# A change to a kernel

A Trainium2 kernel in raw Bass. Each change is traced through the code before it is run; then its result is given, and at the end why.

## The inputs

From the reference program:

~~~python
D_MODEL = 1024
BATCH = 1
SEQ = 512
DEPTH = 2
CHUNK = 64
Q_BLOCK = 128
EPS = 1e-6
SSD_HEAD_DIM = 64
SSD_WIDTH = D_MODEL // 2
SSD_HEADS = SSD_WIDTH // SSD_HEAD_DIM
SSD_GROUPS = 2
SSD_STATE = 64
CONV_WIDTH = 4
XBC_WIDTH = SSD_WIDTH + 2 * SSD_GROUPS * SSD_STATE
POOL_WINDOWS = (2, 4, 8, 16)
POOL_GROUPS = len(POOL_WINDOWS)
POOL_WIDTH = D_MODEL // 4
POOL_GROUP_DIM = POOL_WIDTH // POOL_GROUPS
SB_HEAD_DIM = 64
SB_WIDTH = D_MODEL // 4
SB_HEADS = SB_WIDTH // SB_HEAD_DIM
MIX_WIDTH = SSD_WIDTH + POOL_WIDTH + SB_WIDTH
IN_WIDTH = SSD_WIDTH + XBC_WIDTH + SSD_HEADS + POOL_WIDTH + 3 * SB_WIDTH
PEER_HEADS = 8
PEER_TOPK = 16
N_KEYS = 128
N_EXPERTS = N_KEYS * N_KEYS
PEER_QDIM = 256
PEER_HALF = PEER_QDIM // 2
PEER_BLOCK = 128
kernel_name = "hybrid_ssd_pool_stickbreak_peer"
_drawn_inputs = setup_inputs
def setup_inputs(seed: int = 0):
    key = jax.random.key(seed)
    ks = jax.random.split(key, 22)
    L, D = DEPTH, D_MODEL
    f32 = jnp.float32
    nrm = jax.random.normal
    dt0 = jnp.exp(jax.random.uniform(ks[9], (L, SSD_HEADS), f32,
                                     float(np.log(1e-3)), float(np.log(1e-1))))
    return {
        'x': nrm(ks[0], (BATCH, SEQ, D), f32),
        'c': nrm(ks[1], (BATCH, D), f32),
        'ada_w': nrm(ks[2], (L, D, 6 * D), f32) * (0.5 * D ** -0.5),
        'ada_b': nrm(ks[3], (L, 6 * D), f32) * 0.01,
        'mix_norm_g': 1.0 + 0.05 * nrm(ks[4], (L, D), f32),
        'ffn_norm_g': 1.0 + 0.05 * nrm(ks[5], (L, D), f32),
        'w_in': nrm(ks[6], (L, D, IN_WIDTH), f32) * D ** -0.5,
        'conv_w': nrm(ks[7], (L, CONV_WIDTH, XBC_WIDTH), f32) * CONV_WIDTH ** -0.5,
        'conv_b': nrm(ks[8], (L, XBC_WIDTH), f32) * 0.01,
        'dt_bias': dt0 + jnp.log(-jnp.expm1(-dt0)),
        'a_log': jnp.log(jax.random.uniform(ks[10], (L, SSD_HEADS), f32, 1.0, 16.0)),
        'd_skip': 1.0 + 0.05 * nrm(ks[11], (L, SSD_HEADS), f32),
        'ssd_norm_g': 1.0 + 0.05 * nrm(ks[12], (L, SSD_WIDTH), f32),
        'pool_w': nrm(ks[13], (L, POOL_GROUPS, POOL_GROUP_DIM, POOL_GROUP_DIM), f32) * POOL_GROUP_DIM ** -0.5,
        'pool_scale': 1.0 + 0.1 * nrm(ks[14], (L, POOL_WIDTH), f32),
        'w_out': nrm(ks[15], (L, MIX_WIDTH, D), f32) * MIX_WIDTH ** -0.5,
        'peer_wq': nrm(ks[16], (L, D, PEER_HEADS * PEER_QDIM), f32) * D ** -0.5,
        'peer_keys': nrm(ks[17], (L, PEER_HEADS, 2, N_KEYS, PEER_HALF), f32) * PEER_HALF ** -0.5,
        'peer_u': nrm(ks[18], (L, N_EXPERTS, D), f32) * D ** -0.5,
        'peer_v': nrm(ks[19], (L, N_EXPERTS, D), f32),
        'final_norm_g': 1.0 + 0.05 * nrm(ks[20], (D,), f32),
    }
def setup_inputs(seed=0):
    import zlib
    import numpy as np
    out = dict(_drawn_inputs(seed))
    spreads = {}
    factors = {'conv_b': 3.489}
    for name, (base, spread) in spreads.items():
        noise = np.random.default_rng([zlib.crc32(name.encode()), seed]).standard_normal(out[name].shape)
        drawn = base * np.exp(spread * noise) if base else spread * noise
        out[name] = jnp.asarray(drawn.astype(out[name].dtype))
    for name, factor in factors.items():
        out[name] = (out[name] * factor).astype(out[name].dtype)
    return out
~~~

## The kernel

This version passes the check below. Parts that the changes do not touch are left out, as marked.

~~~python
from contextlib import ExitStack
import concourse.bass as bass
from concourse import mybir
F32 = mybir.dt.float32
F32R = mybir.dt.float32r
U32 = mybir.dt.uint32
ALU = mybir.AluOpType
ACT = mybir.ActivationFunctionType
AX = mybir.AxisListType
P = 128
LAYERS = 2
D = 1024
KT = D // P
T = 512
NT = T // P
EPS = 1e-6
HEADS = 8
# ... lines 18 to 25 left out
N_Q = 16
N_KEYS = 128
OUT0 = N_IN
WQ0 = OUT0 + N_OUT
U0 = WQ0 + N_Q
# ... lines 31 to 34 left out
PAD = 16
PJW = PAD + T
ADA_SETS = 3
ADA_COLS = 2 * D
ADA_GROUPS = ADA_COLS // T
# ... lines 40 to 42 left out
FIRST_ADA = (0, 2, 1, 4, 3, 6, 5, 7)
assert sorted(FIRST_ADA) == list(range(KT))
SEGS = 16
PH = 8
# ... lines 47 to 94 stand in the diff
          ("w_dt", KT * HEADS), ("pool_w", 2 * P)]
PCOL = {}
_c = 0
for _n, _w in PARAMS:
    PCOL[_n] = (_c, _w)
# ... lines 100 to 104 left out
assert [c for n in range(N_Q - 1) for c in chunks_of(n)] == list(range(GAP_ADA, ADA_CHUNKS))
# ... lines 106 to 112 left out
class Steps:
    def __init__(self, eng, sem, settled=None):
        self.eng, self.sem, self.settled, self.n = eng, sem, settled, 0
    def settle(self):
        self.eng.sem_inc(self.settled, 1)
    def mark(self, ins):
        ins.then_inc(self.sem, 1)
        self.n += 1
        return self.n
    def link(self, ins):
        ins.then_inc(self.sem, 1)
        self.n += 1
        self.eng.wait_ge(self.sem, self.n)
def build(nc, xT, cT, final_g, adaw, wst, params, keysT, u_0, u_1, v_0, v_1, g_dram, a_dram, outT):
    u_rows, v_rows = (u_0, u_1), (v_0, v_1)
    ctx = ExitStack()
    with ctx:
        def sb(name, shape, dt=F32, where=ctx):
            return where.enter_context(nc.sbuf_tensor(name, shape, dt))
        def sem(name):
            return ctx.enter_context(nc.semaphore(name))
        ident = sb("ident", [P, P])
        tri_le = sb("tri_le", [P, P])
        tri_ge = sb("tri_ge", [P, P])
# ... lines 137 to 143 stand in the diff
        par = sb("par", [P, NPAR])
# ... lines 145 to 150 stand in the diff
        w_hi = [sb(f"w_hi{s}", [P, KT, P], F32R) for s in range(2)]
        w_lo = [sb(f"w_lo{s}", [P, KT, P], F32R) for s in range(2)]
# ... lines 153 to 184 left out
        h32 = sb("h32", [P, KT, T], where=mixer)
# ... lines 186 to 217 left out
        mixer.close()
        mixed = h32
        router = ExitStack()
        sb("r_pad", [P, N_IN * PJW], where=router)
        sb("r_h32", [P, KT * T], where=router)
        sb("r_nrm", [P, 4 * T], where=router)
        keys = sb("keys", [P, SEGS, N_KEYS], where=router)
        qT = sb("qT", [P, 2, T], where=router)
        idxT = sb("idxT", [P, 3, TD], where=router)
        sb("r_idx", [P, 3 * TG], where=router)
        topv = sb("topv", [P, NT, SEGS, TOPK], where=router)
        topi = sb("topi", [P, NT, SEGS, TOPK], where=router)
# ... lines 230 to 239 stand in the diff
        sc2 = sb("sc2", [P, NT, N_KEYS], where=r2)
        cand = sb("cand", [P, PH, TOPK * TOPK], where=r2)
        cand2 = sb("cand2", [P, PH, TOPK * TOPK], where=r2)
        bestv = sb("bestv", [P, PH, TOPK], where=r2)
        bestp = sb("bestp", [P, PH, TOPK], U32, where=r2)
        posu = sb("posu", [P, 2, HK], U32, where=r2)
        pick = sb("pick", [P, HK, TOPK], where=r2)
        route = sb("route", [P, 3, HK], where=r2)
        gsum = sb("gsum", [P, 2, PH], where=r2)
        r2.close()
        r3 = ExitStack()
        oneh = [sb(f"oneh{s}", [P, 2, QUAD, P], where=r3) for s in range(2)]
        stage = [sb(f"stage{s}", [P, N_KEYS, GCHUNK], where=r3) for s in range(2)]
# ... lines 253 to 266 stand in the diff
        ada_buf = sb("ada_buf", [P, ADA_SLOTS, ADA_COLS], where=late)
        sb("to_rows", [P, 29728 - 29056], where=late)
        ada_row = [sb(f"ada_row{s}", [P, T], where=late) for s in range(2)]
        late.close()
# ... lines 271 to 274 left out
        pooled = sb("pooled", [P, 2, T], where=before_att)
        dt_part = pooled[:, 0, :]
        before_att.close()
        bank = [ctx.enter_context(nc.psum_tensor(f"bank{i}", [P, T], F32)) for i in range(8)]
# ... lines 279 to 371 left out
        s_rt = sem("route_ready")
        s_rtt = sem("route_transposed")
        s_idx = sem("route_rows_ready")
        s_oh = sem("one_hots_ready")
        s_gh = sem("gated_one_hots_ready")
        s_hsh = sem("gather_rhs_shifted")
# ... lines 378 to 383 stand in the diff
        s_gm = sem("gate_matrices_done")
        s_gv = sem("gate_matrices_taken")
        s_gst = [sem(f"gates_stored{s}") for s in range(2)]
        s_gin = [sem(f"gates_in{s}") for s in range(2)]
        s_ast = [sem(f"act_stored{s}") for s in range(2)]
        s_ain = [sem(f"act_in{s}") for s in range(2)]
        s_cp = sem("coef_product_ready")
# ... lines 391 to 405 left out
        def _(sp):
            sp.dma_start(cond[:, :], cT).then_inc(s_cin, 16)
            for h in range(2):
                half = slice(h * KT // 2, (h + 1) * KT // 2)
                sp.dma_start(x[:, half, :], xT[:, half, :]).then_inc(s_in[h], 16)
# ... lines 411 to 419 left out
            def load_acts(l, g):
                s = g % 2
                if g >= 2:
                    sp.wait_ge(s_cp, l * N_KEYS + (g - 1) * GROUP)
                for q in range(2):
                    sp.wait_ge(s_ast[q], (l * GROUPS + g + 1) * 16)
# ... lines 426 to 432 left out
            sp.dma_start(par[:, :], params[0]).then_inc(s_par, 16)
            for k in (1, 3, 5):
                sp.dma_start(ada_place(k), adaw[0, k]).then_inc(s_ada0[k], 16)
            load_w(0, 0)
            sp.dma_start(ada_place(7), adaw[0, 7]).then_inc(s_ada0[7], 16)
            load_w(0, 1)
            load_w(0, 2)
            sp.dma_start(fin_g[:, :], final_g).then_inc(s_fgin, 16)
            for l in range(LAYERS):
                for n in range(0 if l > 0 else RAWS, STREAM):
                    if l > 0 and n == RAWS:
                        sp.wait_ge(s_gate, l + 1)
                        sp.dma_start(par[:, :], params[l]).then_inc(s_par, 16)
                    if n == OUT0 + 5:
                        sp.wait_ge(s_ymix, l + 1)
# ... lines 448 to 454 stand in the diff
                    if n == U0 + GATE1 + 12:
                        load_acts(l, 1)
                    if n == U0 + GATE1 + 14:
                        load_gates(l, 1)
                    if EV0 + 6 <= n < STREAM - 2 and (n - EV0 + 2) % GROUP == 0:
# ... lines 460 to 464 left out
            for k in range(KT):
                sp.wait_ge(s_fin, k + 1)
                sp.dma_start(outT[:, k, :], x[:, k, :]).then_inc(s_ret, 16)
            sp.wait_ge(s_ret, KT * 16)
        @block.gpsimd
        def _(pool):
# ... lines 471 to 473 left out
            pool.memset(ident[:, :], 0.0).then_inc(s_const, 1)
            pool.memset(tri_le[:, :], 1.0).then_inc(s_const, 1)
            pool.memset(tri_ge[:, :], 1.0).then_inc(s_const, 1)
# ... lines 477 to 483 stand in the diff
                               base=0, pattern=[[-1, P]], channel_multiplier=1).then_inc(s_const, 1)
            pool.affine_select(out=tri_le[:, :], in_=tri_le[:, :], compare_op=ALU.is_ge, fill=0.0,
                               base=0, pattern=[[1, P]], channel_multiplier=-1).then_inc(s_const, 1)
            pool.affine_select(out=tri_ge[:, :], in_=tri_ge[:, :], compare_op=ALU.is_ge, fill=0.0,
                               base=0, pattern=[[-1, P]], channel_multiplier=1).then_inc(s_const, 1)
            pool.affine_select(out=tri_lt[:, :], in_=tri_lt[:, :], compare_op=ALU.is_gt, fill=0.0,
                               base=0, pattern=[[1, P]], channel_multiplier=-1).then_inc(s_const, 1)
# ... lines 491 to 509 left out
                                   ALU.subtract).then_inc(s_wl, 1)
            def gather(l, k):
# ... lines 512 to 517 stand in the diff
                    in_offset=bass.IndirectOffsetOnAxis(ap=gidx[:, k % UG:k % UG + 1], axis=0)
                ).then_inc(s_g[n % RING], 16)
# ... lines 520 to 537 left out
        def _(act):
# ... lines 539 to 574 left out
            for l in range(LAYERS):
# ... lines 576 to 695 left out
                for n in range(N_Q):
# ... lines 697 to 699 left out
                    nc.scalar.activation(qT[:, s, :], bank[s][:, :], ACT.Copy).then_inc(s_taken, 1)
# ... lines 701 to 706 left out
                for n in range(N_KEYS):
                    for q in quads_of(n):
                        act.wait_ge(s_oh, l * QUADS + q + 1)
                        for t in range(QUAD):
                            oh = oneh[q % OH_SLOTS][:, 1, t, :]
                            ins = nc.scalar.activation(oh, oh, ACT.Copy, scale=idxT[:, 2, q * QUAD + t:q * QUAD + t + 1])
                        ins.then_inc(s_gh, 1)
# ... lines 714 to 717 left out
                    nc.scalar.activation(act_out[:, p % 2, n % 2, :], bank[n % 2][:, 0:TD], ACT.Gelu).then_inc(s_taken, 1)
                    if n == 1:
# ... lines 720 to 741 stand in the diff
                        e = slice(part * STORE_KEYS, (part + 1) * STORE_KEYS)
                        act.wait_ge(s_gv, l * QUADS + (c + 1) * CHUNK_QUADS + 2)
                        act.dma_start(g_dram[c][:, e, :].rearrange("p e t -> p (e t)"),
                                      stage[c % 2][:, e, :].rearrange("p e t -> p (e t)")).then_inc(s_gst[c % 2], 16)
                    if n >= N_KEYS - 2:
                        b = n - (N_KEYS - 2)
                        act.wait_ge(s_cp, l * N_KEYS + b + 1)
                        nc.scalar.activation(c_hi[:, b, :], coef[:, b, :], ACT.Copy).then_inc(s_chi, 1)
                act.wait_ge(s_gd, l * GATHERS + UG)
                nc.scalar.activation(gcoef[:, :], gact[:, :], ACT.Gelu).then_inc(s_ga, 1)
                for b in range(N_KEYS):
                    if b + 2 < N_KEYS:
                        act.wait_ge(s_cp, l * N_KEYS + b + 3)
                        nc.scalar.activation(c_hi[:, (b + 2) % GROUP, :], coef[:, b % 2, :], ACT.Copy).then_inc(s_chi, 1)
# ... lines 756 to 764 left out
        def _(pe):
            mm = nc.tensor.matmul
# ... lines 767 to 806 left out
            for l in range(LAYERS):
# ... lines 808 to 1109 left out
                def u_tile(n, s):
                    project(l, U0 + n, s, tokens=slice(TG, T))
                def route_rows(tt):
                    pe.wait_ge(s_rt, l * (NT - 1) + tt)
# ... lines 1114 to 1119 stand in the diff
                if l == 0:
                    modulation(1, 1, 4)
                    modulation(1, 2, 4)
                else:
# ... lines 1124 to 1130 stand in the diff
                        u_tile(i * 2 + j, j)
# ... lines 1132 to 1146 stand in the diff
                            pe.wait_ge(s_gh, l * QUADS + u + 1 + i * per)
                            pe.wait_ge(s_gv, l * QUADS + u + 1 + i * per)
                            for t in range(QUAD):
# ... lines 1150 to 1155 stand in the diff
                def v_block(b, j, first=False, final=False):
                    pe.wait_ge(s_wh, l * STREAM + b + (EV0 + 1))
                    pe.wait_ge(s_wl, l * STREAM + b + (EV0 + 1))
                    pe.wait_ge(s_coef, l * N_KEYS + b + 1)
                    for k in (2, 3, 4, 5, 6, 7, 0, 1) if first else range(KT):
                        if first and k < 2:
                            pe.wait_ge(s_taken, l * TAKEN + TAKEN + 1 + k)
                        for w, c in ((w_hi, c_hi), (w_hi, c_lo), (w_lo, c_hi)):
                            last = mm(bank[k][:, TG:T], w[j % 2][:, k, :], c[:, j, :],
                                      start=(first and w is w_hi and c is c_hi), stop=(final and w is w_lo))
# ... lines 1166 to 1172 stand in the diff
                pe.wait_ge(s_gv, l * QUADS + QUADS + 2)
                if l == 0:
                    pe.wait_ge(s_modr, 1)
                for j in range(GROUP):
                    v_block(j, j, first=(j == 0))
# ... lines 1178 to 1186 left out
        def _(dve):
# ... lines 1188 to 1207 left out
            def modulated(l, which):
# ... lines 1209 to 1213 left out
                for k in range(KT):
                    dve.wait_ge(s_hh, l * HI_PARTS + (which * (KT + 4) + k + 1))
                    v.scalar_tensor_tensor(hL[:, k, :], h32[:, k, :], mod[:, 3 * which, k:k + 1],
                                           hH[:, k, :].bitcast(F32), ALU.add, ALU.subtract).then_inc(s_rhs, 1)
# ... lines 1218 to 1220 left out
            for j, p0, w in ((0, 0, 2), (0, 64, 4), (1, 0, 8), (1, 64, 16)):
                ins = v.tensor_scalar(inv_count[p0:p0 + 64, j, :], inv_count[p0:p0 + 64, j, :], float(w), None, ALU.min)
            ins.then_inc(s_const, 1)
            dve.wait_ge(s_const, 12)
# ... lines 1225 to 1230 stand in the diff
            for l in range(LAYERS):
                dve.wait_ge(s_par, (l + 1) * 16)
                v.memset(pj[:, 0:CONVS, 0:PAD], 0.0)
                v.memset(pj[:, XP0:XP0 + 2, 0:PAD], 0.0)
# ... lines 1235 to 1241 left out
                sums = bank[4] if l == 0 else mod_raw
# ... lines 1243 to 1249 left out
                for k in range(KT):
                    ins = v.tensor_scalar(h32[:, k, :], h32[:, k, :], mod[:, 0, k:k + 1], None, ALU.add)
                ins.then_inc(s_h32, 1)
                q = lambda n: tiny[:, n, :]
                def conv(j):
                    dve.wait_ge(s_taken, l * TAKEN + (XS0 + j + 3))
                    src = lambda w: pj[:, XS0 + j, PAD - 3 + w:PJW - 3 + w]
# ... lines 1257 to 1335 left out
                def scan_taken(tt):
                    dve.wait_ge(s_y, l * NT + tt + 1)
                    if tt < NT - 1:
                        for g in range(2):
# ... lines 1340 to 1342 left out
                            if tt == 0:
                                ins = v.tensor_copy(st, gain)
                            else:
                                total = tiny[r, 13, tt * HEADS + 4 * g:tt * HEADS + 4 * g + 4].unsqueeze(2).broadcast_to([64, 4, HD])
                                link(v.tensor_tensor(st, st, total, ALU.mult))
                                ins = v.tensor_tensor(st, st, gain, ALU.add)
                            if g == 1:
                                ins.then_inc(s_st, 1)
                    if tt == 0:
                        v.tensor_copy(y_tok[:, tt, :], bank[3][:, :]).then_inc(s_yv, 1)
                    else:
                        for g in range(2):
                            c = slice(g * 256, (g + 1) * 256)
                            ins = v.tensor_tensor(heads(y_tok[:, tt, c]), heads(bank[4 + g][:, c]),
                                                  by_head(9, tt)[:, 4 * g:4 * g + 4, :], ALU.mult)
                        link(ins)
                        v.tensor_tensor(y_tok[:, tt, :], y_tok[:, tt, :], bank[3][:, :], ALU.add).then_inc(s_yv, 1)
                def zs_from(h, places, rows):
                    for i in rows:
# ... lines 1362 to 1367 stand in the diff
                    if n == 5:
                        time_step_log()
# ... lines 1370 to 1385 left out
                    if n == 13:
                        dve.wait_ge(s_pm, l + 1)
                        for j in range(2):
                            ins = v.tensor_scalar(mixed[:, 4 + j, :], bank[2 + 4 * j][:, :], pcol("pool_scale")[:, j:j + 1], None, ALU.mult)
                        ins.then_inc(s_pmv, 1)
# ... lines 1391 to 1406 left out
                    if n == 9:
                        dve.wait_ge(s_taken, l * TAKEN + (XP0 + 1 + 3))
                        link(v.tensor_tensor(pool_a[:, :, 1:], xp[:, :, 1:], xp[:, :, :PJW - 1], ALU.add))
# ... lines 1410 to 1421 stand in the diff
                    dve.wait_ge(s_yt, l * 4 + j + 1)
                    v.scalar_tensor_tensor(xbc[:, j, :], xbc[:, j, :], pcol("d_skip")[:, j:j + 1],
                                           bank[Y_BANK[j]][:, :], ALU.mult, ALU.add).then_inc(s_ydv, 1)
                dve.wait_ge(s_zsi, l + 1)
                dve.wait_ge(s_ydv, l * 4 + 4)
                for j in range(4):
                    v.tensor_tensor(xbc[:, j, :], xbc[:, j, :], pj[:, Z0 + j, PAD:PJW], ALU.mult).then_inc(s_ygv, 1)
# ... lines 1429 to 1432 left out
                def att_keep(h):
# ... lines 1434 to 1436 left out
                    for i in range(NT):
                        ins = v.tensor_tensor(lk[:, O4[i]:O4[i] + P], lk[:, O4[i]:O4[i] + P], tri_lt[:, :], ALU.mult)
                    ins.then_inc(s_nlk, 1)
                def att_arg(h):
                    w = arg[h % 2]
                    dve.wait_ge(s_cum, l * 4 + h + 1)
                    for i in range(NT):
                        b, o = ATT_BANK[h % 2][i]
                        ins = v.tensor_tensor(w[:, O4[i]:O4[i] + W4[i]], zs[h][:, O4[i]:O4[i] + W4[i]],
                                              bank[b][:, o:o + W4[i]], ALU.subtract)
                    link(ins)
                    for i in range(NT):
                        ins = v.tensor_scalar(w[:, O4[i]:O4[i] + P], w[:, O4[i]:O4[i] + P], 0.0, None, ALU.min)
                    ins.then_inc(s_arg, 1)
                def att_masked(h):
                    w = arg[h % 2]
                    dve.wait_ge(s_w, l * 4 + h + 1)
                    for i in range(NT):
                        ins = v.tensor_tensor(w[:, O4[i]:O4[i] + P], w[:, O4[i]:O4[i] + P], tri_lt[:, :], ALU.mult)
# ... lines 1456 to 1543 left out
                lo(l, WQ0)
                lo(l, WQ0 + 1)
# ... lines 1546 to 1553 stand in the diff
                rest = (sc2[:, :, :], cand2[:, 0:2, :].rearrange("p h (a b) -> p (h a) b", a=2))
                def index_rows(n):
# ... lines 1556 to 1558 left out
                for n in range(N_Q + 1):
                    first = second = 0
                    if n < N_Q - 1:
                        lo(l, WQ0 + n + 3)
                    if n < N_Q:
                        dve.wait_ge(s_sc, l * N_Q + n + 3)
                        steps.settle()
                        first = mark(each(lambda tt: v.max(topv[:, tt, n, 0:8], scored(n, tt))))
                    if n >= 2:
                        dve.wait_ge(s_dve, listed)
                        first = mark(index_rows(n - 2))
# ... lines 1570 to 1573 left out
                    if n < N_Q:
                        dve.wait_ge(s_dve, first)
# ... lines 1576 to 1585 left out
                link(index_rows(N_Q - 1))
                steps.settle()
# ... lines 1588 to 1603 stand in the diff
                    n = l * QUADS + q
                    if n >= OH_SLOTS:
                        dve.wait_ge(s_gm, n - OH_SLOTS + 1)
                    full = [P, 2, QUAD, P]
                    v.tensor_tensor(oneh[q % OH_SLOTS][:, :, :, :], iota[:, :].unsqueeze(1).unsqueeze(1).broadcast_to(full),
                                    idxT[:, 0:2, q * QUAD:(q + 1) * QUAD].unsqueeze(3).broadcast_to(full),
                                    ALU.is_equal).then_inc(s_oh, 1)
# ... lines 1611 to 1613 left out
                for tt in range(NT):
# ... lines 1615 to 1636 left out
                    for a in range(2):
                        pk = pick[:, :, :]
                        pk4 = pick[:, :, :].rearrange("p (h k) j -> p h k j", h=PH)
                        link(v.tensor_tensor(pk, pos_at[:, a, :].unsqueeze(2).broadcast_to([P, HK, TOPK]),
                                             iota[:, 0:TOPK].unsqueeze(1).broadcast_to([P, HK, TOPK]), ALU.is_equal))
                        link(v.tensor_tensor(pk4, pk4, rows_at[:, :, a, :].unsqueeze(2).broadcast_to(full), ALU.mult))
                        if a == 0 and tt >= 2:
                            dve.wait_ge(s_rtt, l * (NT - 1) + tt - 1)
                        link(v.reduce_sum(route[:, a, :], pk, AX.X))
# ... lines 1646 to 1678 stand in the diff
                    if n == GATE0 - 1:
# ... lines 1680 to 1691 stand in the diff
                k = 0
                for b in range(N_KEYS):
# ... lines 1694 to 1706 left out
                for k in range(KT):
# ... lines 1708 to 1711 left out
                    v.scalar_tensor_tensor(x[:, k, :], bank[k][:, :], mod[:, 5, k:k + 1], x[:, k, :],
                                           ALU.mult, ALU.add).then_inc(s_x, 1)
# ... lines 1714 to 1723 left out
def kernel(**inputs):
# ... lines 1725 to 1770 left out
    }
# ... lines 1772 to 1778 stand in the diff
    r = run_bass_kernel_spmd(nc, [arrays], core_ids=[0])
    got = r.results[0]["outT"]
    return got.transpose(2, 1, 0).reshape(1, T, D)
~~~

## The check

Each version is built for the chip and then run in the instruction-level simulator with its race detector on. The run must end, and the outputs must be finite and agree with the reference within bounds. A version can fail by a data race, a semaphore race, a deadlock, NaN or inf, wrong values, a read of memory that it has not written, or a refusal by the build. The simulator fills memory that was never written with NaN and refuses most reads of bytes that still belong to an earlier tile.

## Change 1, to the kernel above

~~~diff
--- before.py
+++ after.py
@@ -47,48 +47,53 @@
 TOPK = 16
 HK = PH * TOPK
 assert HK == P
-TG = P
+EXTRA = 16
+TG = P + EXTRA
 TD = T - TG
 RAWS = 3
 GROUP = 4
 GROUPS = N_KEYS // GROUP
 GCHUNK = 64
-GCHUNKS = TD // GCHUNK
+GSTORED = 4
+GLAST = TD - 5 * GCHUNK
 QUAD = 4
 QUADS = TD // QUAD
 CHUNK_QUADS = GCHUNK // QUAD
+assert GLAST % QUAD == 0 and 0 < GLAST <= GCHUNK
 PICK_TILES = 10
 GATE0 = 44
-GATE1 = 108
+GATE1 = 106
 GATE_LOOP = 8
 OH_SLOTS = 4
 POOL_LO0 = U0 + 2
-POOL_LO1 = U0 + NT * PICK_TILES + 2
+GATHER0 = 37
+POOL_LO1 = U0 + GATHER0 + 2
 def quads_of(n):
     if not GATE0 <= n < GATE1:
         return []
     i = n - GATE0
     first = i // 2 * 3 + i % 2
-    return [first] if i % 2 == 0 else [first, first + 1]
+    return [q for q in ([first] if i % 2 == 0 else [first, first + 1]) if q < QUADS]
 assert [q for n in range(N_KEYS) for q in quads_of(n)] == list(range(QUADS))
 STORES = 4
 STORE_KEYS = N_KEYS // STORES
 def stores_of(n):
-    return [(c, part) for c in range(GCHUNKS) for part in range(STORES)
+    return [(c, part) for c in range(GSTORED) for part in range(STORES)
             if (c + 1) * CHUNK_QUADS - 1 in quads_of(n - part)]
-assert sum(len(stores_of(n)) for n in range(N_KEYS)) == GCHUNKS * STORES
+assert sum(len(stores_of(n)) for n in range(N_KEYS)) == GSTORED * STORES
 RING = 5
-UG = HK
+UG = HK + EXTRA
 GATHERS = 2 * UG
-PICKED = NT * PICK_TILES
 U_GATHERS = [0] * N_KEYS
-for _n in range(PICKED, GATE1):
-    U_GATHERS[_n] = 1 if _n < GATE0 or len(quads_of(_n + 1)) == 2 and _n % GATE_LOOP else 2
-for _n in range(GATE1, N_KEYS):
-    U_GATHERS[_n] = 1
-U_GATHERS[PICKED] += UG - sum(U_GATHERS)
-assert sum(U_GATHERS) == UG
-V_GATHERS = [0] + [2 if _b in (2, 4) else 1 for _b in range(1, N_KEYS - 1)] + [0]
+for _n in range(GATHER0, GATE0):
+    U_GATHERS[_n] = 2
+for _n in range(GATE0, GATE1):
+    U_GATHERS[_n] = 2 if len(quads_of(_n + 1)) < 2 or _n % GATE_LOOP == 0 else 1
+for _n in range(GATE1, N_KEYS - 1):
+    U_GATHERS[_n] = 2 if _n % 3 == 2 else 1
+U_GATHERS[GATHER0] += UG - sum(U_GATHERS)
+assert sum(U_GATHERS) == UG and U_GATHERS[N_KEYS - 1] == 0, sum(U_GATHERS)
+V_GATHERS = [0] + [2 if _b % 7 == 2 else 1 for _b in range(1, N_KEYS - 1)] + [0]
 assert sum(V_GATHERS) == UG
 PARAMS = [("ada_b", 48), ("g_mix", KT), ("g_ffn", KT), ("conv_w", 24), ("conv_b", 6), ("ssd_g", 4),
           ("pool_scale", 2), ("d_skip", 4), ("dt_bias", HEADS), ("a_log", HEADS),
@@ -137,7 +142,10 @@
         tri_lt = sb("tri_lt", [P, P])
         ones = sb("ones", [P, P])
         iota = sb("iota", [P, P])
-        inv_count = sb("inv_count", [P, 2, T])
+        inv_count = sb("inv_count", [P, 2, PAD])
+        htok2 = sb("htok2", [P, D])
+        slot_of = sb("slot_of", [P, PH])
+        token_of = sb("token_of", [P, EXTRA])
         x = sb("x", [P, KT, T])
         cond = sb("cond", [P, KT])
         fin_g = sb("fin_g", [P, KT])
@@ -145,6 +153,10 @@
         mod = sb("mod", [P, 6, KT])
         mod_raw = sb("mod_raw", [P, 6 * KT])
         gs = sb("gs", [P, 2, KT])
+        over_h = ExitStack()
+        vacc = sb("vacc", [P, D], where=over_h)
+        vacc2 = sb("vacc2", [P, D], where=over_h)
+        over_h.close()
         hH = sb("hH", [P, KT, T], F32R)
         hL = sb("hL", [P, KT, T], F32R)
         w_raw = sb("w_raw", [P, RAWS, D])
@@ -230,10 +242,12 @@
         act_out = sb("act_out", [P, 2, 2, TD], where=router)
         ring = sb("ring", [P, RING, D], where=router)
         htok = sb("htok", [P, D], where=router)
+        coef = htok[:, 0:2 * TD].rearrange("p (s t) -> p s t", s=2)
         gidx = sb("gidx", [P, UG], U32, where=router)
         ggate = sb("ggate", [P, UG], where=router)
         gact = sb("gact", [P, UG], where=router)
         gcoef = sb("gcoef", [P, UG], where=router)
+        spread = gcoef[:, 0:P]
         router.close()
         r2 = ExitStack()
         i16 = sb("i16", [P, 2, NT, TOPK], U32, where=r2)
@@ -253,14 +267,13 @@
         sb("r3_idx", [P, 20256 - 18432], where=r3)
         oneh += [sb(f"oneh{s}", [P, 2, QUAD, P], where=r3) for s in range(2, OH_SLOTS)]
         r3.close()
+        last_gates = stage[1][:, :, :].rearrange("p e t -> p (e t)")[:, 0:N_KEYS * GLAST].rearrange("p (e t) -> p e t", e=N_KEYS)
         ex = ExitStack()
-        gates = [sb(f"gates{s}", [P, GCHUNKS, GROUP, GCHUNK], where=ex) for s in range(2)]
+        gates = [sb(f"gates{s}", [P, GSTORED, GROUP, GCHUNK], where=ex) for s in range(2)]
+        sb("ex_to_last", [P, 16384 - 2048], where=ex)
         act_in = [sb(f"act_in{s}", [P, 2, 2, TD], where=ex) for s in range(2)]
         c_hi = sb("c_hi", [P, GROUP, TD], F32R, where=ex)
         c_lo = sb("c_lo", [P, GROUP, TD], F32R, where=ex)
-        sb("ex_to_nrm", [P, 13600 - 9216], where=ex)
-        vacc = sb("vacc", [P, D], where=ex)
-        coef = sb("coef", [P, 2, TD], where=ex)
         ex.close()
         late = ExitStack()
         sb("late_pad", [P, 22912], where=late)
@@ -378,6 +391,9 @@
         s_htr = sem("gather_rhs_transposed")
         s_htv = sem("gather_rhs_ready")
         s_gidx = sem("gather_rows_known")
+        s_xtr = sem("extra_rows_spread")
+        s_gidx2 = sem("extra_gather_rows_known")
+        s_htr2 = sem("extra_gather_rhs_spread")
         s_g = [sem(f"gathered{s}") for s in range(RING)]
         s_gd = sem("gathered_used")
         s_ga = sem("gather_gelu_ready")
@@ -448,7 +464,8 @@
                         sp.dma_start(keys[:, :, :], keysT[l]).then_inc(s_keys, 16)
                     if n == U0 + GATE1 + 8:
                         for s in range(2):
-                            sp.wait_ge(s_gst[s], (l + 1) * (GCHUNKS // 2) * STORES * 16)
+                            sp.wait_ge(s_gst[s], (l + 1) * (GSTORED // 2) * STORES * 16)
+                        sp.wait_ge(s_gv, (l + 1) * QUADS + 2)
                         load_acts(l, 0)
                     if n == U0 + GATE1 + 10:
                         load_gates(l, 0)
@@ -477,7 +494,7 @@
             pool.memset(tri_lt[:, :], 1.0).then_inc(s_const, 1)
             pool.iota(iota[:, :], pattern=[[1, P]], base=0, channel_multiplier=0,
                       allow_small_or_imprecise_dtypes=True).then_inc(s_const, 1)
-            pool.iota(inv_count[:, :, :], pattern=[[0, 2], [1, T]], base=1, channel_multiplier=0,
+            pool.iota(inv_count[:, :, :], pattern=[[0, 2], [1, PAD]], base=1, channel_multiplier=0,
                       allow_small_or_imprecise_dtypes=True).then_inc(s_const, 1)
             pool.wait_ge(s_const, 7)
             pool.affine_select(out=ident[:, :], in_=ident[:, :], compare_op=ALU.not_equal, fill=1.0,
@@ -512,6 +529,8 @@
                 n = l * GATHERS + k
                 if n >= RING:
                     pool.wait_ge(s_gd, n - RING + 1)
+                if k == HK:
+                    pool.wait_ge(s_gidx2, l + 1)
                 rows = u_rows[l] if k < UG else v_rows[l]
                 pool.indirect_dma_start(
                     out=ring[:, n % RING, :], out_offset=None, in_=rows[:, :],
@@ -720,22 +739,28 @@
                         act.wait_ge(s_htr, l + 1)
                         for h in range(2):
                             nc.scalar.activation(htok[:, h * T:(h + 1) * T], bank[6 + h][:, :], ACT.Copy).then_inc(s_htv, 1)
+                    if n == 2 * PICK_TILES + 1:
+                        act.wait_ge(s_htr2, l + 1)
+                        for h in range(2):
+                            nc.scalar.activation(htok2[:, h * T:(h + 1) * T], bank[6 + h][:, :], ACT.Copy).then_inc(s_htv, 1)
                     tt, m = n // PICK_TILES, n % PICK_TILES
                     if tt < NT and m == (6 if tt == 0 else 4):
                         act.wait_ge(s_shift, l * NT + tt + 1)
                         nc.scalar.activation(bestv[:, :, :], bestv[:, :, :], ACT.Exp).then_inc(s_gexp, 1)
                     if 2 <= tt <= NT and m == 1:
                         act.wait_ge(s_rtt, l * (NT - 1) + tt - 1)
-                        nc.scalar.activation(idxT[:, :, (tt - 2) * P:(tt - 1) * P],
-                                             bank[2][:, 0:3 * P].rearrange("p (a b) -> p a b", a=3),
+                        t0 = EXTRA if tt == 2 else 0
+                        nc.scalar.activation(idxT[:, :, (tt - 2) * P - EXTRA + t0:(tt - 1) * P - EXTRA],
+                                             bank[2][:, 0:3 * P].rearrange("p (a b) -> p a b", a=3)[:, :, t0:P],
                                              ACT.Copy).then_inc(s_idx, 1)
                     for q in quads_of(n):
                         c, i = q // CHUNK_QUADS, q % CHUNK_QUADS
-                        if i == 0 and l * GCHUNKS + c >= 2:
-                            act.wait_ge(s_gst[c % 2], (l * (GCHUNKS // 2) + c // 2) * STORES * 16)
+                        if i == 0 and c >= 2:
+                            act.wait_ge(s_gst[c % 2], (l * (GSTORED // 2) + c // 2) * STORES * 16)
+                        home = stage[c % 2] if c <= GSTORED else last_gates
                         act.wait_ge(s_gm, l * QUADS + q + 1)
                         nc.scalar.activation(
-                            stage[c % 2][:, :, i * QUAD:(i + 1) * QUAD].rearrange("p e t -> p t e"),
+                            home[:, :, i * QUAD:(i + 1) * QUAD].rearrange("p e t -> p t e"),
                             bank[2 + q % 2][:, :].rearrange("p (t e) -> p t e", t=QUAD),
                             ACT.Copy).then_inc(s_gv, 1)
                     for c, part in stores_of(n):
@@ -1114,6 +1139,16 @@
                     for a in range(3):
                         last = nc.tensor.transpose(bank[2][:, a * P:(a + 1) * P], route[:, a, :], ident[:, :])
                     last.then_inc(s_rtt, 1)
+                def extra_rhs():
+                    pe.wait_ge(s_htv, l * 4 + 2)
+                    for k in range(KT):
+                        last = mm(bank[6 + k // 4][:, k % 4 * P:(k % 4 + 1) * P],
+                                  htok2[:, k * P:(k + 1) * P], ident[:, :],
+                                  start=True, stop=True)
+                    last.then_inc(s_htr2, 1)
+                def extra_rows():
+                    mm(bank[3][:, 0:3 * HK], spread[0:32, :],
+                       route[0:32, :, :].rearrange("p a j -> p (a j)"), start=True, stop=True).then_inc(s_xtr, 1)
                 u_tile(0, 0)
                 scores(N_Q - 1, 1)
                 u_tile(1, 1)
@@ -1124,7 +1159,7 @@
                     pe.wait_ge(s_arg, l * 4 + 4)
                 pe.wait_ge(s_hsh, l + 1)
                 for k in range(KT):
-                    last = nc.tensor.transpose(bank[6 + k // 4][:, k % 4 * P:(k % 4 + 1) * P], h32[:, k, 0:TG], ident[:, :])
+                    last = nc.tensor.transpose(bank[6 + k // 4][:, k % 4 * P:(k % 4 + 1) * P], h32[:, k, 0:P], ident[:, :])
                 last.then_inc(s_htr, 1)
                 with pe.Fori(1, PICK_TILES) as i:
                     for j in range(2):
@@ -1132,15 +1167,19 @@
                 for tt in range(2, NT + 1):
                     u_tile(tt * PICK_TILES, 0)
                     u_tile(tt * PICK_TILES + 1, 1)
+                    if tt == 2:
+                        extra_rhs()
                     route_rows(tt - 1)
+                    if tt == 2:
+                        extra_rows()
                     with pe.Fori(tt * PICK_TILES // 2 + 1, (tt + 1) * PICK_TILES // 2 if tt < NT else GATE0 // 2) as i:
                         for j in range(2):
                             u_tile(i * 2 + j, j)
                 pe.wait_ge(s_idx, l * (NT - 1) + NT - 1)
                 steps.settle()
                 per = GATE_LOOP // 2 * 3
-                with pe.Fori(0, (GATE1 - GATE0) // GATE_LOOP) as i:
-                    for j in range(GATE_LOOP):
+                def gate_tiles(i, tiles):
+                    for j in range(tiles):
                         u_tile(i * GATE_LOOP + (GATE0 + j), j % 2)
                         for u in quads_of(GATE0 + j):
                             pe.wait_ge(s_oh, l * QUADS + u + 1 + i * per)
@@ -1150,6 +1189,19 @@
                                 last = mm(bank[2 + u % 2][:, t * P:(t + 1) * P], oneh[u % OH_SLOTS][:, 0, t, :],
                                           oneh[u % OH_SLOTS][:, 1, t, :], start=True, stop=True)
                             last.then_inc(s_gm, 1)
+                loops = (GATE1 - GATE0) // GATE_LOOP
+                with pe.Fori(0, loops) as i:
+                    gate_tiles(i, GATE_LOOP)
+                for n in range(GATE0 + loops * GATE_LOOP, GATE1):
+                    u_tile(n, n % 2)
+                    for u in quads_of(n):
+                        pe.wait_ge(s_oh, l * QUADS + u + 1)
+                        pe.wait_ge(s_gh, l * QUADS + u + 1)
+                        pe.wait_ge(s_gv, l * QUADS + u + 1)
+                        for t in range(QUAD):
+                            last = mm(bank[2 + u % 2][:, t * P:(t + 1) * P], oneh[u % OH_SLOTS][:, 0, t, :],
+                                      oneh[u % OH_SLOTS][:, 1, t, :], start=True, stop=True)
+                        last.then_inc(s_gm, 1)
                 with pe.Fori(GATE1 // 2, N_KEYS // 2) as i:
                     for j in range(2):
                         u_tile(i * 2 + j, j)
@@ -1166,7 +1218,8 @@
                         if final:
                             if k == 0:
                                 pe.wait_ge(s_gd, (l + 1) * GATHERS)
-                            last = nc.tensor.transpose(bank[k][:, 0:TG], vacc[:, k * P:(k + 1) * P], ident[:, :])
+                            nc.tensor.transpose(bank[k][:, 0:P], vacc[:, k * P:(k + 1) * P], ident[:, :])
+                            last = mm(bank[k][:, P:TG], vacc2[:, k * P:(k + 1) * P], token_of[:, :], start=True, stop=True)
                             if k < KT - 1:
                                 last.then_inc(s_out, 1)
                     last.then_inc(s_tile, 1)
@@ -1225,6 +1278,8 @@
             v.reciprocal(inv_count[:, :, :], inv_count[:, :, :]).then_inc(s_const, 1)
             dve.wait_ge(s_const, 13)
             v.reduce_sum(dt_sum, ident[:, :].rearrange("p (j r) -> p r j", j=4)[:, 0:HEADS, :], AX.X).then_inc(s_const, 1)
+            v.reduce_sum(slot_of[:, :], ident[:, :].rearrange("p (s j) -> p s j", s=PH), AX.X)
+            v.reduce_sum(token_of[:, :], ident[:, :].rearrange("p (s j) -> p j s", s=PH), AX.X)
             v.memset(eps_x, D * EPS).then_inc(s_const, 1)
             v.memset(eps_y, 2 * P * EPS).then_inc(s_const, 1)
             v.memset(tiny[:, 15, 0:1], 0.0).then_inc(s_gate, 1)
@@ -1362,6 +1417,10 @@
                         b, o = places[i]
                         ins = v.tensor_scalar(zs[h][:, O4[i]:O4[i] + W4[i]], bank[b][:, o:o + W4[i]], HD ** -0.5, None, ALU.mult)
                     return ins
+                def averaged(p0, j, src):
+                    r = slice(p0, p0 + 64)
+                    v.tensor_tensor(pooled[r, j, 0:PAD], src[r, j, PAD:2 * PAD], inv_count[r, j, :], ALU.mult)
+                    return v.tensor_scalar(pooled[r, j, PAD:], src[r, j, 2 * PAD:], inv_count[r, j, PAD - 1:PAD], None, ALU.mult)
                 for n in range(N_IN):
                     if n == 4:
                         time_step_exp()
@@ -1410,12 +1469,12 @@
                         link(v.tensor_tensor(pool_b[:, :, 3:], pool_a[:, :, 3:], pool_a[:, :, 1:PJW - 2], ALU.add))
                     if n == 10:
                         for p0, j, src in ((0, 0, pool_a), (64, 0, pool_b)):
-                            v.tensor_tensor(pooled[p0:p0 + 64, j, :], src[p0:p0 + 64, j, PAD:], inv_count[p0:p0 + 64, j, :], ALU.mult)
+                            averaged(p0, j, src)
                         link(v.tensor_tensor(pool_c[:, 1, 7:], pool_b[:, 1, 7:], pool_b[:, 1, 3:PJW - 4], ALU.add))
                     if n == 11:
                         link(v.tensor_tensor(pool_a[:, 1, 15:], pool_c[:, 1, 15:], pool_c[:, 1, 7:PJW - 8], ALU.add))
                         for p0, j, src in ((0, 1, pool_c), (64, 1, pool_a)):
-                            ins = v.tensor_tensor(pooled[p0:p0 + 64, j, :], src[p0:p0 + 64, j, PAD:], inv_count[p0:p0 + 64, j, :], ALU.mult)
+                            ins = averaged(p0, j, src)
                         link(ins)
                         v.tensor_tensor(pooled[:, :, :], pooled[:, :, :], xp[:, :, PAD:], ALU.subtract).then_inc(s_pool, 1)
                 for j in range(4):
@@ -1546,8 +1605,12 @@
                 normed(2 * l + 1)
                 modulated(l, 1)
                 dve.wait_ge(s_rhs, l * RHS_PARTS + RHS_PARTS)
-                v.tensor_tensor(h32[:, :, 0:TG], h32[:, :, 0:TG], mod[:, 3, :].unsqueeze(2).broadcast_to([P, KT, TG]),
-                                ALU.add).then_inc(s_hsh, 1)
+                link(v.tensor_tensor(h32[:, :, 0:TG], h32[:, :, 0:TG], mod[:, 3, :].unsqueeze(2).broadcast_to([P, KT, TG]),
+                                     ALU.add))
+                v.tensor_copy(spread.rearrange("p (s j) -> p s j", s=PH),
+                              ident[:, 0:EXTRA].unsqueeze(1).broadcast_to([P, PH, EXTRA]))
+                v.tensor_copy(htok2[:, :].rearrange("p (k s j) -> p k s j", k=KT, s=PH),
+                              h32[:, :, P:TG].unsqueeze(2).broadcast_to([P, KT, PH, EXTRA])).then_inc(s_hsh, 1)
                 each = lambda f: [f(tt) for tt in range(NT)][-1]
                 mark = steps.mark
                 scored = lambda n, tt: bank[2 + n % 2][:, tt * P:(tt + 1) * P]
@@ -1588,16 +1651,18 @@
                 def gather_u(k):
                     n = l * GATHERS + k
                     dve.wait_ge(s_g[n % RING], (n // RING + 1) * 16)
-                    v.tensor_tensor_reduce(ring[:, n % RING, :], ring[:, n % RING, :], htok[:, :], 1.0, 0.0,
+                    rhs = htok if k < HK else htok2
+                    v.tensor_tensor_reduce(ring[:, n % RING, :], ring[:, n % RING, :], rhs[:, :], 1.0, 0.0,
                                            ALU.mult, ALU.add, gact[:, k:k + 1]).then_inc(s_gd, 1)
                 def gather_v(k):
                     n = l * GATHERS + UG + k
                     dve.wait_ge(s_g[n % RING], (n // RING + 1) * 16)
-                    if k == 0:
-                        ins = v.tensor_scalar(vacc[:, :], ring[:, n % RING, :], gcoef[:, 0:1], None, ALU.mult)
+                    acc = vacc if k < HK else vacc2
+                    if k in (0, HK):
+                        ins = v.tensor_scalar(acc[:, :], ring[:, n % RING, :], gcoef[:, k:k + 1], None, ALU.mult)
                     else:
                         dve.wait_ge(s_gd, n)
-                        ins = v.scalar_tensor_tensor(vacc[:, :], ring[:, n % RING, :], gcoef[:, k:k + 1], vacc[:, :],
+                        ins = v.scalar_tensor_tensor(acc[:, :], ring[:, n % RING, :], gcoef[:, k:k + 1], acc[:, :],
                                                      ALU.mult, ALU.add)
                     ins.then_inc(s_gd, 1)
                 def one_hots(q):
@@ -1646,33 +1711,50 @@
                     dve.wait_ge(s_gexp, l * NT + tt + 1)
                     link(v.reduce_sum(gsum[:, 0, :], bestv[:, :, :], AX.X))
                     link(v.reciprocal(gsum[:, 1, :], gsum[:, 0, :]))
-                    gate = ggate[:, :] if tt == 0 else route[:, 2, :]
+                    gate = ggate[:, 0:HK] if tt == 0 else route[:, 2, :]
                     ins = v.tensor_tensor(gate.rearrange("p (h k) -> p h k", h=PH), bestv[:, :, :],
                                           gsum[:, 1, :].unsqueeze(2).broadcast_to([P, PH, TOPK]), ALU.mult)
                     if tt == 0:
-                        v.scalar_tensor_tensor(gidx[:, :], route[:, 0, :], float(N_KEYS), route[:, 1, :],
+                        v.scalar_tensor_tensor(gidx[:, 0:HK], route[:, 0, :], float(N_KEYS), route[:, 1, :],
                                                ALU.mult, ALU.add).then_inc(s_gidx, 1)
                     else:
                         ins.then_inc(s_rt, 1)
                     if tt == 0:
                         dve.wait_ge(s_gidx, l + 1)
+                def extra_gathers():
+                    dve.wait_ge(s_xtr, l + 1)
+                    own = pick[:, 0:3 * PH, :]
+                    sums = pick[:, 3 * PH:3 * PH + 3, :]
+                    link(v.tensor_tensor(own.rearrange("p (a s) r -> p a s r", a=3),
+                                         bank[3][:, 0:3 * HK].rearrange("p (a s r) -> p a s r", a=3, s=PH),
+                                         slot_of[:, :].unsqueeze(1).unsqueeze(3).broadcast_to([P, 3, PH, EXTRA]), ALU.mult))
+                    link(v.reduce_sum(sums, own.rearrange("p (a s) r -> p a r s", a=3), AX.X))
+                    v.tensor_copy(ggate[:, HK:UG], sums[:, 2, :])
+                    v.scalar_tensor_tensor(gidx[:, HK:UG], sums[:, 0, :], float(N_KEYS), sums[:, 1, :],
+                                           ALU.mult, ALU.add).then_inc(s_gidx2, 1)
                 def coefs(b):
                     g, j = b // GROUP, b % GROUP
                     s = g % 2
                     if j == 0:
                         dve.wait_ge(s_gin[s], (l * (GROUPS // 2) + g // 2 + 1) * 16)
                         dve.wait_ge(s_ain[s], (l * (GROUPS // 2) + g // 2 + 1) * 16)
-                    v.tensor_tensor(coef[:, b % 2, :].rearrange("p (c t) -> p c t", c=GCHUNKS),
-                                    act_in[s][:, j // 2, j % 2, :].rearrange("p (c t) -> p c t", c=GCHUNKS),
-                                    gates[s][:, :, j, :], ALU.mult).then_inc(s_cp, 1)
+                    act = act_in[s][:, j // 2, j % 2, :]
+                    cut = (GSTORED * GCHUNK, (GSTORED + 1) * GCHUNK)
+                    v.tensor_tensor(coef[:, b % 2, 0:cut[0]].rearrange("p (c t) -> p c t", c=GSTORED),
+                                    act[:, 0:cut[0]].rearrange("p (c t) -> p c t", c=GSTORED),
+                                    gates[s][:, :, j, :], ALU.mult)
+                    v.tensor_tensor(coef[:, b % 2, cut[0]:cut[1]], act[:, cut[0]:cut[1]], stage[0][:, b, :], ALU.mult)
+                    v.tensor_tensor(coef[:, b % 2, cut[1]:TD], act[:, cut[1]:TD], last_gates[:, b, :],
+                                    ALU.mult).then_inc(s_cp, 1)
                 def coef_low(b):
                     dve.wait_ge(s_chi, l * N_KEYS + b + 1)
                     v.tensor_tensor(c_lo[:, b % GROUP, :], coef[:, b % 2, :], c_hi[:, b % GROUP, :].bitcast(F32),
                                     ALU.subtract).then_inc(s_coef, 1)
                 k = 0
-                dve.wait_ge(s_htv, 2 * l + 2)
+                extra_gathers()
+                dve.wait_ge(s_htv, 4 * l + 4)
                 dve.wait_ge(s_wl, l * STREAM + POOL_LO1)
-                for n in range(NT * PICK_TILES, N_KEYS):
+                for n in range(GATHER0, N_KEYS):
                     for _ in range(U_GATHERS[n]):
                         gather_u(k)
                         k += 1
@@ -1680,12 +1762,14 @@
                         dve.wait_ge(s_idx, l * (NT - 1) + NT - 1)
                     for q in quads_of(n + 1):
                         one_hots(q)
+                    if n == N_KEYS - 2:
+                        dve.wait_ge(s_gv, (l + 1) * QUADS + 2)
                     if n >= N_KEYS - 2:
                         coefs(n - (N_KEYS - 2))
                     lo(l, U0 + n + 2)
                     if n >= N_KEYS - 2:
                         coef_low(n - (N_KEYS - 2))
-                    if l == 0 and n == NT * PICK_TILES:
+                    if l == 0 and n == GATHER0:
                         dve.wait_ge(s_adam, 2 * ADA_SETS)
                         v.tensor_copy(mod_raw[:, :], bank[4][:, 0:6 * KT]).then_inc(s_modr, 1)
                 assert k == UG
@@ -1772,7 +1856,7 @@
     arrays = {k: np.ascontiguousarray(v) for k, v in arrays.items()}
     nc = bacc.Bacc("TRN2", target_bir_lowering=False, num_devices=1)
     aps = [nc.dram_tensor(k, v.shape, F32, kind="ExternalInput").ap() for k, v in arrays.items()]
-    g_dram = nc.dram_tensor("gate_matrices", (GCHUNKS, P, N_KEYS, GCHUNK), F32).ap()
+    g_dram = nc.dram_tensor("gate_matrices", (GSTORED, P, N_KEYS, GCHUNK), F32).ap()
     a_dram = nc.dram_tensor("activations", (N_KEYS // 2, P, 2, TD), F32).ap()
     out = nc.dram_tensor("outT", (P, KT, T), F32, kind="ExternalOutput").ap()
     build(nc, *aps, g_dram, a_dram, out)
~~~

### Trace

1. Hunks in order.
   - Constants: TG=144, TD=368, GLAST=48, QUADS=92, GATE1=106, GATHER0=37, UG=144, GSTORED=4.
   - SBUF: `inv_count` shrinks to 16 columns. `htok2`, `slot_of` and `token_of` are new. `vacc` and `vacc2` are laid over `hH`. `coef` is a view of `htok`, `spread` a view of `gcoef`, `last_gates` a view of `stage[1]`.
   - Semaphores: `s_xtr`, `s_gidx2`, `s_htr2`. SP gains a wait on `s_gv`. Pool gains a wait on `s_gidx2`.
   - ACT: an `htok2` copy at n=21, a trimmed `idxT` copy, and `home` chosen per chunk.
   - PE: `extra_rhs` (banks 6, 7), `extra_rows` (bank 3), gate loop tail, two-part final output.
   - DVE: `averaged`, spread and `htok2` preparation, `extra_gathers`, a three-part `coefs`.
   - DRAM: `g_dram` has four chunks.

2. Do the quads still come out? GATE0..GATE1 is 62 tiles, 31 pairs, which would give 93 quads. At i=61, `first` is 91 and 92 is filtered, so quads 0..91 appear once. The Fori runs 62//8 = 7 trips, covering 44..99, and the tail covers 100..105. Per trip `per`=12 quads, so the tail starts at i=56, first=84, which is 7*12. `gate_tiles` computes `i*8+44+j`, as before.

3. Gather counts.
   - Tiles 37..43 give 14 and 106..126 give 28 (n%3==2 holds for 107, 110, ..., 125: 7 of 21).
   - In 44..105, a tile gets 2 when n+1 has fewer than two quads, which is n odd, plus n=104. It also gets 2 when n%8==0 (48, ..., 104, eight even tiles). That is 31+8 twos and 23 ones: 101.
   - The sum is 143, so tile 37 gets one more and the total is 144.
   - V side: 126 tiles, and b%7==2 within 1..126 gives 18, so 144. Both asserts hold.

4. Stage buffers. Chunk 4 goes to `stage[0]` after `s_gst[0]` reaches (2l+2)*64, so chunks 0 and 2 are stored. Chunk 5 goes to `last_gates` after `s_gst[1]` reaches the same for chunks 1 and 3. `last_gates` needs 128*48 = 6144 floats of 8192. In overlay floats `stage[0]` is 2048..10240 and `last_gates` 10240..16384. `gates` takes 0..2048, the pad runs to 16384, and `act_in` starts exactly there. SP's added `s_gv` wait of (l+1)*92+2 guards the tail of the old stage.

5. Spreading of the extra token rows: `spread[m]` = `ident[:, m%16]`, so column m selects token m%16. Product row m then holds the route of token m%16. `slot_of` is 1 at s = m//16, so `own` summed over s leaves route entry (m//16)*16+r. Slots and tokens pair consistently with `token_of`, which is 1 at j = m%16. `htok2` row (s, j) is token j of the extra 16, through `htok2` as lhsT and identity as rhs. The algebra closes.

6. Does ACT's n=21 copy deadlock? PE issues `extra_rhs` after tiles 20 and 21, waiting for `s_htv` 4l+2, which ACT gave at n=1. ACT then waits `s_htr2`, and `route_rows(1)` waits `s_rt` from DVE's tt=1. DVE's tt=1 needs the exp that ACT issues at n=14, which is earlier. No cycle appears.

7. Bank 3. `extra_rows` writes columns 0..383 and DVE reads them in `extra_gathers`. Quad 1 writes bank 3 next. Its `s_gv` wait, l*92+2, does not cover DVE's read, but `s_oh >= l*QUADS + 2` does: `one_hots` is issued after `extra_gathers` in DVE's strict FIFO, with linked steps between. Closed.

8. `route`: is its lifetime extended without a guard? The PE sequence at tt==2 is `route_rows(1)`, with `last.then_inc(s_rtt, 1)` on the third transpose, and then `extra_rows()`. The latter reads `route[0:32, :, :]` as moving operand and increments `s_xtr`. So this read comes after the `s_rtt` increment in PE order.

9. The next writer is DVE in pick tile tt=2. Before `link(v.reduce_sum(route[:, a, :], pk, AX.X))` it has, for a==0, `dve.wait_ge(s_rtt, l * (NT - 1) + tt - 1)`. In layer 0 that is `s_rtt >= 1`, met by the last transpose of `route_rows(1)`. It says nothing of the matmul behind it. DVE may overwrite `route[:, 0, :]` and then `route[:, 1, :]` while PE still reads tile 1's rows.

10. Could another wait close it?
    - `s_xtr` is a new name, and its only wait is `dve.wait_ge(s_xtr, l + 1)` in `extra_gathers`, after all four pick tiles.
    - `s_gexp` for tt=2 comes from ACT at n=24, behind PE's tile 24 and so behind `extra_rows`. However, `dve.wait_ge(s_gexp, l * NT + tt + 1)` stands after both `reduce_sum` writes. It protects only the gate third, `route[:, 2, :]`.
    - The earlier tt=1 exp is at n=14, before the matmul.
    - Lines 1615 to 1636 are left out. They are unchanged and cannot wait on the new semaphore, though a wait on later tile progress there cannot be excluded. Pool holds the low parts from POOL_LO0 up to POOL_LO1, so DVE's `lo` pacing is not expected there.

    The Trainium skill's architecture overview says engines run in parallel and are ordered only by semaphores, so the read and the write are unordered in both layers.

11. `spread` bytes. With N_IN=18 the router overlay is: `r_pad` 9504, then `idxT` from 18720, `act_out` from 22304, `ring` from 23776, `htok` from 28896, `gidx` 29920, `ggate` 30064, `gact` 30208, `gcoef` 30352. `ada_row[1]` in the late overlay is 30240..30752, if both overlays share one base. `spread` occupies 30352..30480, inside it. DVE writes it before its own loop over the Q projections, while layer 0's `modulation(1, 1, 4)` and `modulation(1, 2, 4)` are issued after them. A row copied then would clobber `spread`. The writer of `ada_row` is in left-out lines, so this stays a second suspicion (race or wrong expert rows in layer 0).

12. `coef` over `htok`: 736 of 1024 floats. The first `coefs` is at n=126 on DVE, after all `gather_u` up to HK have read `htok`, and `U_GATHERS[127]` is 0. `vacc` over `hH`: its first writer is gather_v(0) at b=1, and `v_block` follows the U tiles that read `hH`. Gathers also wait for coefficients behind PE's U work. No failure is shown here.

13. Weighing. The `route` hazard follows from printed lines: the PE read comes after the increment that releases DVE's overwrite. It is met at the first pick tile tt=2 of layer 0, before any output. The `spread` overlay may be damaged too, but depends on unseen writers. The forecast is a data race on `route` between PE's `extra_rows` and DVE's `reduce_sum`.

Verdict before the run: it fails with a data race (chance of passing: 12 in 100).

### Result

The version read memory that it had not written, or went out of bounds.

~~~text
RuntimeError: Attempt to read data for sbuf tensor gcoef (id: 73) accessed memory that's potentially conflicting with
  - ada_row1 (line 136, 
~~~

## Trying a fix

Step 11 names it: the message reads `gcoef`, where `spread` lies at 30352..30480 inside `ada_row1`, 30240..30752; its text is cut after line 136. Writing `spread` in pick tile 1 outlives the rows. Steps 8 to 10 name the second slip, cured by DVE waiting on `s_xtr`.

~~~diff
--- before.py
+++ after.py
@@ -1608,6 +1608,4 @@
                 link(v.tensor_tensor(h32[:, :, 0:TG], h32[:, :, 0:TG], mod[:, 3, :].unsqueeze(2).broadcast_to([P, KT, TG]),
                                      ALU.add))
-                v.tensor_copy(spread.rearrange("p (s j) -> p s j", s=PH),
-                              ident[:, 0:EXTRA].unsqueeze(1).broadcast_to([P, PH, EXTRA]))
                 v.tensor_copy(htok2[:, :].rearrange("p (k s j) -> p k s j", k=KT, s=PH),
                               h32[:, :, P:TG].unsqueeze(2).broadcast_to([P, KT, PH, EXTRA])).then_inc(s_hsh, 1)
@@ -1708,8 +1706,12 @@
                         if a == 0 and tt >= 2:
                             dve.wait_ge(s_rtt, l * (NT - 1) + tt - 1)
+                            dve.wait_ge(s_xtr, l + 1)
                         link(v.reduce_sum(route[:, a, :], pk, AX.X))
                     dve.wait_ge(s_gexp, l * NT + tt + 1)
                     link(v.reduce_sum(gsum[:, 0, :], bestv[:, :, :], AX.X))
                     link(v.reciprocal(gsum[:, 1, :], gsum[:, 0, :]))
+                    if tt == 1:
+                        v.tensor_copy(spread.rearrange("p (s j) -> p s j", s=PH),
+                                      ident[:, 0:EXTRA].unsqueeze(1).broadcast_to([P, PH, EXTRA]))
                     gate = ggate[:, 0:HK] if tt == 0 else route[:, 2, :]
                     ins = v.tensor_tensor(gate.rearrange("p (h k) -> p h k", h=PH), bestv[:, :, :],
~~~

The tile 1 exponential follows PE's modulation work, so `spread` is written after the rows are likely finished, and the later gate write's `s_rt` increment releases PE to read it. Waiting for `s_xtr` holds all tile 2 writes of `route` behind `extra_rows`; that matmul needs no tile 2 result, so no cycle arises. The first stop came early in layer 0, so later overlays, gathers and the last coefficients remain untested and carry most of the risk. Chance of passing: 60 in 100.

The patched version passed the check.

The pass confirms that a later first write of `spread` ends the conflict, and that both hunks together satisfy the check; neither ran alone, and the patched version was not run on a chip. It cures the fault. DVE now holds tile 2's first `route` write for `extra_rows`. The same wait at tile 3 and the one in `extra_gathers` add nothing. That modulation is over by then rests partly on left-out lines.

## Why change 1 failed

The deciding rule is the check's own, and holds for most reads: bytes that another tensor has claimed may not be read until they are written again through the reader's tensor. Before the change `gcoef` kept to it, because its first write in a layer was the Gelu after the U gathers, long after the modulation rows. The alias added a first write ahead of them.

For `route`, the rule is that an increment covers no read placed behind it on its engine. Before the change the transposes were PE's last reads of `route`, so `s_rtt` covered them all.

A chip would likely be harmed (not run): a selector overwritten by modulation rows would give wrong `gidx` and `ggate`. How many partitions `ada_row1` is written on is not printed.

The trace in hindsight. Step 11 had the right bytes and the right order, but filed them as a "second suspicion (race or wrong expert rows in layer 0)", and step 13 ranked it below `route`. It took the unseen writer to leave the matter open, although the printed `modulation(1, 1, 4)` stands before the loop that calls `extra_rows`.

The ranking also failed on order. The `route` race needs both the read in `extra_rows` and DVE's `reduce_sum`. The bad `spread` operand belongs to that same matmul, so it stops the run at the read.

Steps 8 to 10 hold as a reading of the code, but no run showed that race alone. The patched version removes it by making DVE wait on `s_xtr` before it writes `route`.

Step 4 names the wrong bytes for SP's added `s_gv` wait. The tail of `stage[1]`, from 16384 on, is last read by the store of chunk 3, which the `s_gst` waits cover. The added wait keeps the loads into `gates`, which lie over `oneh0` and `oneh1`, behind PE's last reads of the one-hots.

To carry over. When a new buffer is made a view of an overlaid tensor, its whole life from the new first write to the last read must be checked against every tensor at the same offsets, because the old tensor's later first write may be what kept it safe.
